# A change to a kernel

A Trainium2 kernel in raw Bass. Each change is traced through the code before it is run; then its result is given, and at the end why.

## The inputs

From the reference program:

~~~python
D_MODEL = 1024
BATCH = 1
SEQ = 256
DEPTH = 2
GRID_W = 64
CTX_LEN = 256
N_MIXERS = 4
N_MOD = 9
BLOCK_Q = 128
ROPE_BASE = 10000.0
EPS = 1e-6
NEG_INF = -1e30
D_FF = 2816
GQA_HEADS = 16
GQA_KV_HEADS = 4
GQA_HEAD_DIM = 64
GQA_WINDOW = 128
DIFF_HEADS = 8
DIFF_HEAD_DIM = 64
HGRN_HEADS = 8
HGRN_KEY_DIM = 128
HGRN_VAL_DIM = D_MODEL // HGRN_HEADS
HGRN_CHUNK = 64
MLA_HEADS = 16
MLA_Q_LORA = 256
MLA_KV_LORA = 256
MLA_NOPE = 64
MLA_ROPE = 32
MLA_V_DIM = 64
RET_HEADS = 4
RET_DK = 128
RET_DV = 128
RET_CHUNK = 128
RET_THETA = 10000.0
DIL_HEADS = 8
DIL_DH = 64
DIL_PATTERNS = ((128, 1), (512, 4), (2048, 16))
DIL_BLOCK = 128
ROPE_THETA = 500000.0
ROT_DIM = DIL_DH // 4
GLA_HEADS = 4
GLA_DK = (D_MODEL // 2) // GLA_HEADS
GLA_DV = D_MODEL // GLA_HEADS
GLA_LOWRANK = 16
GLA_TAU = 16.0
GLA_CHUNK = 64
FFN_HIDDEN = 2816
EVEN_IN = sum(EVEN_SIZES)
EVEN_MIX = RET_HEADS * RET_DV + DIL_HEADS * DIL_DH
GLA_IN = sum(GLA_SIZES)
GLA_MIX = GLA_HEADS * GLA_DV
def setup_inputs(seed=0):
    out = dict(first_inputs(seed))
    for name, value in second_inputs(seed + 1).items():
        if name != "x":
            out[name + "_2"] = value
    return out
def setup_inputs(seed=0):
    import zlib
    import numpy as np
    out = dict(_drawn_inputs(seed))
    spreads = {}
    factors = {'gqa_sinks': 8.0, 'diff_subln_w': 2.794, 'gla_b_a_2': 2.782}
    for name, (base, spread) in spreads.items():
        noise = np.random.default_rng([zlib.crc32(name.encode()), seed]).standard_normal(out[name].shape)
        drawn = base * np.exp(spread * noise) if base else spread * noise
        out[name] = jnp.asarray(drawn.astype(out[name].dtype))
    for name, factor in factors.items():
        out[name] = (out[name] * factor).astype(out[name].dtype)
    return out
~~~

## The kernel

This version passes the check below. Parts that the changes do not touch are left out, as marked.

~~~python
import math
from contextlib import ExitStack
import numpy as np
import concourse.bass as bass
from concourse import mybir
F32 = mybir.dt.float32
F32R = mybir.dt.float32r
U32 = mybir.dt.uint32
ACTF = mybir.ActivationFunctionType
ALU = mybir.AluOpType
AX = mybir.AxisListType
P = 128
S = 256
# ... lines 14 to 22 left out
H_GQA, KV_GQA, HD = 16, 4, 64
# ... lines 24 to 26 left out
H_GLA, GLA_DV, GLA_C, GLA_R = 4, 256, 64, 16
# ... lines 28 to 89 left out
class Gemm:
    def __init__(self, kind, iters, k, t, src, rhs=None, ready=None, dst=None, gate=None, hid0=0, i0=0, ada=None, scale=None):
# ... lines 92 to 97 stand in the diff
        self.order = [("w", b) for b in range(4)]
        self.down = kind == "res" and k == FT
# ... lines 100 to 107 left out
def build(nc, A):
    ctx = ExitStack()
    with ctx:
        def sem(name):
            return ctx.enter_context(nc.semaphore(name))
        def sb(name, shape, dt=F32, stack=ctx):
            return stack.enter_context(nc.sbuf_tensor(name, shape, dt))
        xT = sb("xT", [P, DT, 2 * S])
        XH = sb("XH", [P, DT, 2 * S], F32R)
        XL = sb("XL", [P, DT, 2 * S], F32R)
# ... lines 118 to 132 left out
        ones_e = sb("ones_e", [P, P])
        ones_1 = sb("ones_1", [P, P])
        ident = sb("ident", [P, P])
        sq = sb("sq", [P, 2, 2 * S])
        rstd = sb("rstd", [P, 2 * S])
        tn = sb("tn", [P, 2, 2 * S])
        sg = sb("sg", [P, 2, 2 * S])
        hf = tn
        eps = sb("eps", [P, 1])
        token = sb("token", [P, 16])
        root_seed = sb("root_seed", [P, 1])
# ... lines 144 to 164 left out
            *rope_t("d"), ("d_p", [P, 2, 2, 512], F32), ("d_pt", [P, 2, 512], F32), ("d_small", [P, 16, 8], F32))
        (r_proj, r_vn, r_o, l_o, r_rt, r_mask, r_dmask, r_sm, r_cos, r_sin, r_rot, l_cos, l_sin, l_rot, *l_att) = arena(
# ... lines 167 to 179 stand in the diff
        psum = ctx.enter_context(nc.psum_tensor("bank", [P, 8, 512], F32))
        bank = [psum[:, i, :] for i in range(8)]
# ... lines 182 to 212 left out
        tables = sem("tables")
# ... lines 214 to 261 left out
        def ffn(n, t, gate, wg, wu, wd, ada=((KH, None),)):
            ready, hid0, i0 = (lambda k: (n_low, n["h0"] + k + 1)), state["hid"], 0
            for iters, tile in ada:
                def src(i, kind, b, i0=i0):
                    return at((wg, wu)[b % 2], i * 2 + (2 * i0 + b // 2))
                add(Gemm("up", iters, DT, t, src, x_scaled if n["defer"] else x_in, ready, hid0=hid0, i0=i0, ada=tile,
                         scale=n if n["defer"] else None))
# ... lines 269 to 275 left out
        def proj(n, w, iters, t, dst, col0=0, groups=None, side=None):
            src = (lambda i, _, b: at(w, i * 4 + (col0 // P + b))) if groups is None else (
                lambda i, _, b: at(w, groups[i] * 4 + col0 // P + b))
            g = add(Gemm("proj", iters, DT, t, src,
                            x_scaled if n["defer"] else x_in, lambda k: (n_low, n["h0"] + k + 1), dst=dst,
                            scale=n if n["defer"] else None))
            g.tiles_at, g.side = groups, side or {}
            return g
        def tile_of(g, i, b):
            return g.tiles_at[i] * 4 + b if g.tiles_at else i * 4 + b
        def evicted(g, d):
            group, b = d // 4, d % 4
            i = g.tiles_at.index(group) if g.tiles_at else group
            return dve_bank if b % 2 else act_bank, 2 * (g.e0 + i) + 3 + b // 2
        def out_proj(w, t, ready, gate):
            return add(Gemm("res", 2, DT, t, lambda i, _, b: at(w, i * 4 + b),
                            x_in, ready, gate=gate))
        gate1 = lambda l, n: (lambda d, half: gates[:, l, n, bass.ds(d, 1), half:half + 1].rearrange("p o h -> p (o h)"))
        gate2 = lambda n: (lambda d, half: halves[:, n, bass.ds(d, 1)])
        mix_out = [sem(f"mix_out{m}") for m in range(4)]
        dil_out = sem("dil_out")
        mix_ready = [lambda k: (mix_out[0], k + 1), lambda k: (mix_out[1], k + 1),
                     lambda k: (mix_out[2], k + 1) if k < 4 else (dil_out, k - 3), lambda k: (mix_out[3], k + 1)]
        first_proj = {}
        def mixer(m, n, projs, w_out, t, gate):
# ... lines 301 to 307 stand in the diff
                    (2, 1): [("rope", 1)], (2, 3): [("rope", 2)]}
        DIFF_SIDE = {(0, 3): [("lam_in", 0)], (1, 1): [("lam", 0)], (2, 0): [("lam_out", 0)]}
        for j in range(4):
            DIFF_SIDE.setdefault((1, j), []).append(("rope", j))
            DIFF_SIDE.setdefault((2, j), []).append(("v", j))
# ... lines 313 to 318 stand in the diff
        A1 = ADA_FIRST + 4 * KH
        A2 = A1 + 4 * KH
        last = (2 * ADA_TILES - A2) // 4
# ... lines 322 to 335 left out
        for l in range(2):
            n = plain_norm("pre2", l)
            ffn(n, S, gate2(0), f"ffn_pre_w_gate_2{l}", f"ffn_pre_w_up_2{l}", f"ffn_pre_w_down_2{l}")
            n = plain_norm("mix2", l)
# ... lines 340 to 346 stand in the diff
        def four_on(g, i, j, after):
            if j + 4 < g.n:
# ... lines 349 to 361 left out
        def gqa_k(p, m):
            kv = p // 2
# ... lines 364 to 422 left out
        v_stored = [sem(f"v_stored{m}") for m in range(4)]
        kswap = sem("kswap")
        kswap_stored = sem("kswap_stored")
        def v_groups(m):
# ... lines 427 to 433 left out
            if m == 2:
                for t in range(2):
                    for tile0, c0 in ((8, 0), (24, 512)):
# ... lines 437 to 447 stand in the diff
            return values.rearrange("p (e n) -> p e n", e=2)
        class HeadNorm:
            def __init__(self, name, data, chunks, joined, gate, x0, out):
                self.data, self.chunks, self.joined, self.gate, self.x0, self.out = data, chunks, joined, gate, x0, out
                self.mean = sem(f"{name}_mean")
                self.centred = sem(f"{name}_centred")
                self.squared = sem(f"{name}_squared")
                self.var = sem(f"{name}_var")
                self.root = sem(f"{name}_root")
# ... lines 457 to 469 stand in the diff
            if kind == "gemm":
                seen = what
            if kind == "mix":
                last_proj[what] = seen
# ... lines 474 to 480 left out
        tables_at = {}
# ... lines 482 to 488 left out
        def _(sp):
# ... lines 490 to 562 left out
        def _(pe):
# ... lines 564 to 625 left out
            def gemm(g):
# ... lines 627 to 640 left out
                else:
                    with pe.Fori(1, g.iters) as i:
                        turn(i, False)
                if g.norm:
                    gathered[0] = g.norm
# ... lines 646 to 657 stand in the diff
                        pe.wait_ge(lam_exp, 1)
                    for j, blk in enumerate(blocks):
                        last = nc.tensor.transpose(bank[6 + n % 2][:, j * P:(j + 1) * P], blk, ident[:, :])
                    last.then_inc(v_turned[m], 1)
                elif what == "swap":
# ... lines 663 to 668 stand in the diff
            def rope_turn(m, n):
                src, tile, rot, _, _ = ropes[m][n]
                pe.wait_ge(tables, tables_at[m])
                for d in (tile, tile + 1):
                    pe.wait_ge(*evicted(rope_from(m, n), d))
# ... lines 674 to 684 left out
            def banks_free(g):
                pe.wait_ge(act_bank, 2 * (g.e0 + g.iters) + 2)
                pe.wait_ge(dve_bank, 2 * (g.e0 + g.iters) + 2)
                pe.wait_ge(res_done, g.r0 + 2)
# ... lines 689 to 694 left out
            def turn_v(m):
                for n, (blocks, _) in enumerate(v_groups(m)):
                    if n >= 2:
                        pe.wait_ge(v_stored[m], n - 1)
                    for j, blk in enumerate(blocks):
                        last = nc.tensor.transpose(bank[6 + n % 2][:, j * P:(j + 1) * P], blk, ident[:, :])
                    last.then_inc(v_turned[m], 1)
# ... lines 702 to 742 left out
            def head_norm(h):
                w = S if h.joined else 2 * S
                def stat(c, src, b, done):
                    if h.joined:
                        for e in range(2):
                            last = nc.tensor.matmul(bank[b][:, 0:S], ones_e[:, :], src[:, e, :], start=(e == 0), stop=(e == 1))
                    else:
                        last = nc.tensor.matmul(bank[b][:, 0:w], ones_e[:, :], src, start=True, stop=True)
                    last.then_inc(done, 1)
                for step in range(h.chunks + 1):
                    if step < h.chunks:
                        if step >= 2:
                            pe.wait_ge(h.centred, step - 1)
                        stat(step, h.data[:, 2 * step:2 * step + 2, :], step % 2, h.mean)
                    if step == 0:
                        continue
                    c = step - 1
                    pe.wait_ge(h.squared, c + 1)
                    if c >= 2:
                        pe.wait_ge(h.gated, c - 1)
                    stat(c, sq[:, c % 2, :].rearrange("p (e n) -> p e n", e=2), 2 + c % 2, h.var)
# ... lines 764 to 873 left out
            def mix2():
# ... lines 875 to 878 left out
                pe.wait_ge(v_stored[2], 4)
                pe.wait_ge(roped[2], len(ropes[2]))
                for h in range(H_RET):
# ... lines 882 to 887 left out
                    if h >= 2:
                        pe.wait_ge(mix_in[2], h - 1)
# ... lines 890 to 892 left out
                                     stop=True).then_inc(ret_o, 1)
                pe.wait_ge(mix_in[2], H_RET)
# ... lines 895 to 961 stand in the diff
                    gemm(what)
                elif kind == "norm":
                    norm_sums(what)
                elif kind == "mix":
                    mixes[what]()
        @block.scalar
        def _(act):
            count = [0]
            def link(ins):
                count[0] += 1
                ins.then_inc(act_self, 1)
                act.wait_ge(act_self, count[0])
            act.wait_ge(in_loaded, 48)
            act.wait_ge(setup_done, 1)
            nc.scalar.activation(csil[:, :, :], csil[:, :, :], ACTF.Silu).then_inc(csil_ready, 1)
            act.wait_ge(call_loaded, 16)
            nc.scalar.activation(c_all[:, :, :], c_all[:, :, :], ACTF.Silu).then_inc(call_ready, 1)
            def high(g, i, j):
# ... lines 980 to 984 left out
            def body(g, i, after):
                q = i * g.n + g.p0
                t = g.t
                for j, (kind, b) in enumerate(g.order):
# ... lines 989 to 991 left out
                    elif g.kind == "up" and b % 2 == 0:
                        act.wait_ge(piece_done, q + (j + 1))
                        nc.scalar.activation(sg[:, b // 2, 0:t], bank[b][:, 0:t], ACTF.Silu).then_inc(act_bank, 1)
                    if g.kind == "proj" and b % 2 == 0 and not g.scale:
                        act.wait_ge(piece_done, q + (j + 1))
                        nc.scalar.activation(g.dst[:, bass.ds(tile_of(g, i, b), 1), 0:t], bank[b][:, 0:t].rearrange("p (o n) -> p o n", o=1),
                                             ACTF.Copy).then_inc(act_bank, 1)
# ... lines 999 to 1008 left out
                    if g.kind == "up" and b == 3:
                        hidden(g, i, 1)
# ... lines 1011 to 1017 stand in the diff
                                         ACTF.Copy).then_inc(v_stored[m], 1)
# ... lines 1019 to 1027 stand in the diff
            def square(n, k):
                t = n["t"]
                act.wait_ge(res_done, x_ready(n, k))
                act.wait_ge(sq_sum, DT * n["i"] + (k if k > 1 else 0))
                nc.scalar.activation(sq[:, min(k, 1), 0:t], xT[:, k, 0:t], ACTF.Square).then_inc(sq_ready, 1)
            def hidden(g, i, half):
                f = i * 2 + (2 * g.i0 + half)
                act.wait_ge(dve_bank, 2 * (g.e0 + i) + (3 + half))
                nc.scalar.activation(HH[:, bass.ds(f, 1), 0:g.t], hf[:, half:half + 1, 0:g.t], ACTF.Copy).then_inc(hid_high, 1)
# ... lines 1037 to 1083 left out
            def store_v(m):
                for n, (_, dst) in enumerate(v_groups(m)):
                    act.wait_ge(v_turned[m], n + 1)
                    nc.scalar.activation(dst, bank[6 + n % 2][:, :].rearrange("p (g n) -> p g n", g=4), ACTF.Copy).then_inc(v_stored[m], 1)
# ... lines 1088 to 1168 left out
            def mix1():
                n = len(D_JOBS)
                for s in range(n + 5):
# ... lines 1172 to 1176 left out
                    if s < n:
# ... lines 1178 to 1180 left out
                        for m in range(2):
                            last = nc.scalar.activation(d_p[:, s % 2, m, :], bank[2 * (s % 2) + m], ACTF.Exp, bias=d_small[:, s, m:m + 1],
                                                        scale=HD ** -0.5, accum_out=d_small[:, s, 2 + m:3 + m])
# ... lines 1184 to 1186 left out
                    if s >= 5:
# ... lines 1188 to 1192 left out
                        nc.scalar.activation(sq[:, (i // 4) % 2, (i % 4) * P:(i % 4 + 1) * P], d_o[:, t, h * P:(h + 1) * P],
                                             ACTF.Square, accum_out=d_ss[:, t * 8 + h:t * 8 + h + 1]).then_inc(d_sem["squared"], 1)
                act.wait_ge(d_sem["squared"], n)
                nc.scalar.activation(d_ss[:, :], d_ss[:, :], ACTF.Sqrt, scale=1.0 / P, bias=eps[:, 0:1]).then_inc(dif_root, 1)
                for i in range(4):
                    act.wait_ge(dif_turned, i + 1)
                    nc.scalar.activation(XH[:, 2 * i:2 * i + 2, 0:S], bank[i][:, :].rearrange("p (e n) -> p e n", e=2), ACTF.Copy,
                                         scale=d_lw[:, 0:1]).then_inc(dif_high, 1)
            def mix2():
                store_v(2)
                for h in range(H_RET):
                    act.wait_ge(ret_o, h + 1)
                    nc.scalar.activation(r_o[:, h, :], bank[2 + h % 2][:, 0:256], ACTF.Copy).then_inc(mix_in[2], 1)
# ... lines 1206 to 1229 stand in the diff
                if kind == "gemm":
                    gemm(what)
                elif kind == "norm":
                    norm_act(what)
# ... lines 1234 to 1242 left out
        def _(dve):
            count = [0]
            def link(ins):
                count[0] += 1
                ins.then_inc(dve_self, 1)
                dve.wait_ge(dve_self, count[0])
# ... lines 1249 to 1260 left out
            def low(g, i, j):
# ... lines 1262 to 1330 left out
            def body(g, i, after):
                q, t = i * g.n + g.p0, g.t
                for j, (kind, b) in enumerate(g.order):
# ... lines 1334 to 1372 left out
                    if four_on(g, i, j, after):
                        low(*four_on(g, i, j, after))
                    if g.kind == "up" and g.ada is not None:
                        ada_dot(g, i, b)
                    if g.kind == "up" and b == 3:
# ... lines 1378 to 1384 stand in the diff
                            lam_out()
                if g.ada is not None:
                    ada_keep(g, i)
            def scaled_low(n, k):
                dve.wait_ge(n_high, n["h0"] + k + 1)
                nc.vector.scalar_tensor_tensor(out=XL[:, k, S:2 * S], in0=xT[:, k, 0:S], scalar=n["weight"](k, 0),
                                               in1=XH[:, k, S:2 * S].bitcast(F32), op0=ALU.mult, op1=ALU.subtract).then_inc(n_low, 1)
            def hidden_low(g, i, half):
                f = i * 2 + (2 * g.i0 + half)
                dve.wait_ge(hid_high, g.hid0 + f + 1)
                nc.vector.tensor_tensor(HL[:, bass.ds(f, 1), 0:g.t], hf[:, half:half + 1, 0:g.t],
                                        HH[:, bass.ds(f, 1), 0:g.t].bitcast(F32), ALU.subtract).then_inc(hid_low, 1)
# ... lines 1397 to 1503 left out
            def head_norm(h):
                def centre(c):
                    d = h.data[:, 2 * c:2 * c + 2, :]
                    dve.wait_ge(h.mean, c + 1)
                    nc.vector.tensor_tensor(d, d, stat_of(h, bank[c % 2][:, :]), ALU.subtract).then_inc(h.centred, 1)
                centre(0)
                for c in range(h.chunks):
                    if c + 1 < h.chunks:
                        centre(c + 1)
                    d = h.data[:, 2 * c:2 * c + 2, :]
                    r = tn[:, c % 2, 0:S if h.joined else 2 * S]
                    dve.wait_ge(h.sig, c + 1)
                    link(nc.vector.tensor_tensor(d, d, sg[:, c % 2, :].rearrange("p (e n) -> p e n", e=2), ALU.mult))
                    dve.wait_ge(h.root, c + 1)
                    link(nc.vector.reciprocal(r, r))
                    nc.vector.tensor_tensor(d, d, stat_of(h, tn[:, c % 2, :]), ALU.mult).then_inc(h.gated, 1)
                    dve.wait_ge(h.high, c + 1)
                    nc.vector.tensor_tensor(XL[:, h.x0 + 2 * c:h.x0 + 2 * c + 2, 0:S], d,
                                            XH[:, h.x0 + 2 * c:h.x0 + 2 * c + 2, 0:S].bitcast(F32), ALU.subtract).then_inc(h.out, 2)
            def rope(m, n):
                src, tile, _, _, sin = ropes[m][n]
                dve.wait_ge(tables, tables_at[m])
                dve.wait_ge(rot_done[m], n + 1)
                if n >= 2:
                    dve.wait_ge(roped[m], n - 1)
                rt = rope_tmp[m][:, n % 2, :].rearrange("p (e n) -> p e n", e=2)
                nc.vector.tensor_tensor(rt, bank[4 + n % 2].rearrange("p (e n) -> p e n", e=2),
                                        sin[:, :].rearrange("p (o n) -> p o n", o=1).to_broadcast([P, 2, S]),
                                        ALU.mult).then_inc(rot_read[m], 1)
                dve.wait_ge(rot_read[m], n + 1)
                dve.wait_ge(cos_done[m], n + 1)
                nc.vector.tensor_tensor(src[:, tile:tile + 2, 0:S], rt, rope_cos[m][:, n % 2, :].rearrange("p (e n) -> p e n", e=2),
                                        ALU.add).then_inc(roped[m], 1)
# ... lines 1537 to 1612 left out
            def mix1():
# ... lines 1614 to 1625 left out
                for i in range(4):
                    o = d_o[:, :, i * 256:i * 256 + 256].rearrange("p t (h n) -> p t h n", h=2)
                    inv = d_ss[:, :].rearrange("p (t h o) -> p t h o", t=2, o=1)[:, :, 2 * i:2 * i + 2, :]
                    nc.vector.tensor_tensor(o, o, inv.to_broadcast([P, 2, 2, P]), ALU.mult).then_inc(dif_scaled, 1)
                for i in range(4):
                    dve.wait_ge(dif_high, i + 1)
                    nc.vector.scalar_tensor_tensor(
                        out=XL[:, 2 * i:2 * i + 2, 0:S], in0=bank[i][:, :].rearrange("p (e n) -> p e n", e=2), scalar=d_lw[:, 0:1],
                        in1=XH[:, 2 * i:2 * i + 2, 0:S].bitcast(F32), op0=ALU.mult, op1=ALU.subtract).then_inc(mix_out[1], 2)
            def mix2():
                rotate(2)
                for h in range(H_RET):
                    dve.wait_ge(ret_scores, h + 1)
                    if h >= 2:
                        dve.wait_ge(ret_o, h - 1)
# ... lines 1641 to 1693 stand in the diff
                    if what.kind == "proj" and what is last_proj[3]:
                        nc.vector.memset(a_wr[:, :, :], 0.0).then_inc(gs["zero"], 1)
                    gemm(what)
                elif kind == "norm":
# ... lines 1698 to 1719 left out
    arrays["gla_w_in_2"] = tiled(gla_in[:, 0:3072], DT)
# ... lines 1721 to 1734 left out
    both = np.stack([np.asarray(inputs["c"]).reshape(-1), np.asarray(inputs["c_ctx"]).reshape(-1)])
# ... lines 1736 to 1753 left out
~~~

## The check

Each version is built for the chip and then run in the instruction-level simulator with its race detector on. The run must end, and the outputs must be finite and agree with the reference within bounds. A version can fail by a data race, a semaphore race, a deadlock, NaN or inf, wrong values, a read of memory that it has not written, or a refusal by the build. The simulator fills memory that was never written with NaN and refuses most reads of bytes that still belong to an earlier tile.

## Change 1, to the kernel above

~~~diff
--- before.py
+++ after.py
@@ -92,6 +92,7 @@
         self.scale = scale
         self.side = {}
         self.tiles_at = None
+        self.mix = None
         self.kind, self.iters, self.k, self.t, self.src, self.rhs, self.ready = kind, iters, k, t, src, rhs, ready
         self.dst, self.gate, self.hid0, self.i0 = dst, gate, hid0, i0
         self.ada = ada
@@ -167,13 +168,13 @@
             ("r_proj", [P, 28, S], F32), ("r_vn", [P, 2, 1024], F32), ("r_o", [P, 4, S], F32), ("l_o", [P, 2, 512], F32),
             ("r_rt", [P, 2, S], F32), ("r_mask", [P, 4, 384], F32), ("r_dmask", [P, 2, S], F32),
             ("r_sm", [P, 2, 384], F32), *rope_t("r"), *rope_t("l"), *att_tiles("l"))
-        (a_proj, a_vn, a_kn, a_o, a_la, a_zm, a_b, a_el, a_st, a_sm, a_sum, a_mask, a_low, a_w2, a_ba,
+        (a_proj, a_vn, a_kn, a_o, a_la, a_zm, a_b, a_el, a_st, a_sm, a_sum, a_mask, a_low, a_w2, a_ba, a_vm,
          a_wr, a_wh, a_wl) = arena(
             ("a_proj", [P, 24, S], F32), ("a_vn", [P, 2, 1024], F32), ("a_kn", [P, 2, 512], F32),
             ("a_o", [P, 8, S], F32), ("a_la", [P, 2, 512], F32), ("a_zm", [P, 2, 512], F32),
             ("a_b", [P, 4, S], F32), ("a_el", [P, 4, S], F32),
             ("a_st", [P, 2, 3, S], F32), ("a_sm", [P, 2, S], F32), ("a_sum", [P, P], F32), ("a_mask", [P, S], U32),
-            ("a_low", [GLA_R, S], F32), ("a_w2", [GLA_R, 512], F32), ("a_ba", [1, 512], F32),
+            ("a_low", [GLA_R, S], F32), ("a_w2", [GLA_R, 512], F32), ("a_ba", [1, 512], F32), ("a_vm", [P, 4, 2], F32),
             ("a_wr", [P, DT, P], F32), ("a_wh", [P, DT, P], F32R), ("a_wl", [P, DT, P], F32R))
         a_eb = a_zm[:, :, :].rearrange("p a (h n) -> p (a h) n", h=2)
         a_en = a_b
@@ -301,7 +302,7 @@
             steps.append(("mix_start", m))
             first_proj[m] = len(gemms)
             for w, iters, tt, dst, col0, *more in projs:
-                proj(n, w, iters, tt, dst, col0, *more)
+                proj(n, w, iters, tt, dst, col0, *more).mix = m
             steps.append(("mix", m))
             out_proj(w_out, t, mix_ready[m], gate)
         GQA_SIDE = {(1, 1): [("rope", 0), ("v", 0)], (1, 2): [("v", 1)], (1, 3): [("swap", 0), ("swap", 1)],
@@ -313,6 +314,12 @@
             DIFF_SIDE.setdefault((3, j), []).append(("v", 4 + j))
             if j > 0:
                 DIFF_SIDE[(3, j)].append(("rope", 3 + j))
+        GLA_SIDE = {(0, 2): [("wsplit", 0)], (1, 0): [("low", 0)], (1, 1): [("lowc", 0)], (1, 2): [("z", 0)],
+                    (1, 3): [("z", 1), ("znabs", 0)], (2, 0): [("znabs", 1)], (2, 1): [("softplus", 0)], (2, 3): [("la", 0)],
+                    (3, 0): [("sums", 0)], (3, 1): [("v", 0), ("b", 0)], (3, 2): [("v", 1), ("eb", 0), ("bd", 0)],
+                    (3, 3): [("en", 0), ("qt", 0)], (4, 0): [("v", 2), ("ko", 0)], (4, 1): [("v", 3), ("kt", 0)],
+                    (4, 2): [("kturn", 0), ("vc", 0)], (4, 3): [("vc", 1)], (5, 0): [("silu", 0), ("vc", 2)],
+                    (5, 1): [("silu", 1), ("vc", 3)], (5, 2): [("silu", 2)]}
         def derive(t0, t1):
             steps.append(("derive", (t0, t1)))
         steps.append(("first", None))
@@ -340,7 +347,7 @@
             if l == 0:
                 mixer(2, n, [("ab_w_in_2", 7, S, r_proj, 0)], "ab_w_out_2", S, gate2(1))
             else:
-                mixer(3, n, [("gla_w_in_2", 6, S, a_proj, 0)], "gla_w_out_2", S, gate2(1))
+                mixer(3, n, [("gla_w_in_2", 6, S, a_proj, 0, None, GLA_SIDE)], "gla_w_out_2", S, gate2(1))
             n = plain_norm("post2", l)
             ffn(n, S, gate2(0), f"ffn_post_w_gate_2{l}", f"ffn_post_w_up_2{l}", f"ffn_post_w_down_2{l}")
         plain_norm("final2", 0, "out")
@@ -437,11 +444,13 @@
                         out.append(([r_proj[:, tile0 + i, t * P:(t + 1) * P] for i in range(4)],
                                     r_vn[:, t, c0:c0 + 512].rearrange("p (g n) -> p g n", g=4)))
             if m == 3:
-                for t in range(2):
-                    for c0 in (0, 4):
+                for c0 in (0, 4):
+                    for t in range(2):
                         out.append(([a_proj[:, 8 + c0 + i, t * P:(t + 1) * P] for i in range(4)],
                                     a_vn[:, t, c0 * P:c0 * P + 512].rearrange("p (g n) -> p g n", g=4)))
             return out
+        def gla_kv(h, n):
+            return bank[h % 2][:, S:2 * S] if n == 1 else bank[2 + h % 2][:, n // 2 * S:(n // 2 + 1) * S]
         def stat_of(h, values):
             if h.joined:
                 return values[:, 0:S].rearrange("p (o n) -> p o n", o=1).to_broadcast([P, 2, S])
@@ -457,13 +466,13 @@
                 self.gated = sem(f"{name}_gated")
                 self.high = sem(f"{name}_high")
                 self.sig = sem(f"{name}_sig")
-        hn = {2: HeadNorm("rhn", r_o, 2, False, (r_proj, 12), 0, mix_out[2]),
-              3: HeadNorm("ahn", a_o, 4, True, (a_proj, 16), 0, mix_out[3])}
+        hn = {2: HeadNorm("rhn", r_o, 2, False, (r_proj, 12), 0, mix_out[2])}
         mix_in = [sem(f"mix_in{m}") for m in range(4)]
         ret_scores, ret_masked, ret_o = sem("ret_scores"), sem("ret_masked"), sem("ret_o")
         lam_prod, lam_sum, lam_exp = sem("lam_prod"), sem("lam_sum"), sem("lam_exp")
         gs = {n: sem("gla_" + n) for n in ("wsplit", "low", "lowc", "z", "znabs", "ln", "la", "b", "bs", "eb", "qt", "kt", "bd", "el",
-                                           "ko", "kturn", "kstore", "sc", "sm", "kv", "st", "zero", "o")}
+                                           "ko", "kturn", "kstore", "sc", "sm", "kv", "st", "zero", "o", "vc", "silu", "sq", "og", "var", "root",
+                                           "on", "high")}
         last_proj = {}
         seen = None
         for kind, what in steps:
@@ -646,12 +655,16 @@
                     if not g.norm["defer"]:
                         gathered_sum(g.norm)
             def side(g, what, n):
-                m = 0 if g is last_proj[0] else 1
+                m = g.mix
                 if what == "rope":
                     rope_turn(m, n)
                 elif what == "v":
                     blocks, _ = v_groups(m)[n]
-                    pe.wait_ge(*evicted(g, (10 if m == 0 else 8) + n))
+                    if m == 3:
+                        for d in range(4):
+                            pe.wait_ge(*evicted(g, 8 + 4 * (n // 2) + d))
+                    else:
+                        pe.wait_ge(*evicted(g, (10 if m == 0 else 8) + n))
                     if n >= 2:
                         pe.wait_ge(v_stored[m], n - 1)
                     if m == 1 and n == 1:
@@ -663,6 +676,14 @@
                     pe.wait_ge(roped[0], 1)
                     pe.wait_ge(v_stored[0], n + 1)
                     nc.tensor.matmul(bank[6 + n][:, :], g_swap[:, :], g_proj[:, 8 + n, :], start=True, stop=True).then_inc(kswap, 1)
+                elif what == "low":
+                    gla_low()
+                elif what == "z":
+                    gla_z(n)
+                elif what == "sums":
+                    gla_sums()
+                elif what == "kturn":
+                    gla_k_turn()
                 elif what == "lam":
                     pe.wait_ge(lam_prod, 1)
                     nc.tensor.matmul(bank[7][:, 0:2], ones_1[0:64, :], d_lw[0:64, 8:10], start=True, stop=True).then_inc(lam_sum, 1)
@@ -895,67 +916,84 @@
                 head_norm(hn[2])
                 pe.wait_ge(hn[2].gated, 2)
                 attention(dil)
-            def mix3():
-                pe.wait_ge(tables, tables_at[3])
-                banks_free(last_proj[3])
+            def gla_low():
                 pe.wait_ge(gs["wsplit"], 1)
                 for k in range(DT):
                     nc.tensor.matmul(bank[4][:, 0:S], a_wh[:, k, :], XH[:, k, S:2 * S], start=(k == 0), stop=False)
                     nc.tensor.matmul(bank[4][:, 0:S], a_wh[:, k, :], XL[:, k, S:2 * S], start=False, stop=False)
                     last = nc.tensor.matmul(bank[4][:, 0:S], a_wl[:, k, :], XH[:, k, S:2 * S], start=False, stop=(k == DT - 1))
                 last.then_inc(gs["low"], 1)
+            def gla_z(t):
+                pe.wait_ge(tables, tables_at[3])
                 pe.wait_ge(gs["lowc"], 1)
-                for t in range(2):
-                    nc.tensor.matmul(bank[t][:, :], a_low[:, t * P:(t + 1) * P], a_w2[:, :], start=True, stop=False)
-                    nc.tensor.matmul(bank[t][:, :], ones_1[0:1, :], a_ba[:, :], start=False, stop=True).then_inc(gs["z"], 1)
-                turn_v(3)
+                nc.tensor.matmul(bank[6 + t][:, :], a_low[:, t * P:(t + 1) * P], a_w2[:, :], start=True, stop=False)
+                nc.tensor.matmul(bank[6 + t][:, :], ones_1[0:1, :], a_ba[:, :], start=False, stop=True).then_inc(gs["z"], 1)
+            def gla_sums():
                 pe.wait_ge(gs["la"], 1)
                 for h in range(H_GLA):
                     for t in range(2):
                         c0 = (h % 2) * S + t * P
-                        last = nc.tensor.matmul(bank[2 + h // 2][:, c0:c0 + P], a_la[:, t, h * P:(h + 1) * P], a_sum[:, :],
+                        last = nc.tensor.matmul(bank[4 + h // 2][:, c0:c0 + P], a_la[:, t, h * P:(h + 1) * P], a_sum[:, :],
                                                 start=True, stop=True)
                 last.then_inc(gs["b"], 1)
-                pe.wait_ge(v_stored[3], 4)
+            def gla_k_turn():
+                pe.wait_ge(gs["bs"], 1)
                 pe.wait_ge(gs["ko"], 1)
                 for t in range(2):
                     for h in range(H_GLA):
-                        last = nc.tensor.transpose(bank[6 + t][:, h * P:(h + 1) * P], a_el[:, h, t * P:(t + 1) * P], ident[:, :])
+                        last = nc.tensor.transpose(bank[4 + t][:, h * P:(h + 1) * P], a_el[:, h, t * P:(t + 1) * P], ident[:, :])
                     last.then_inc(gs["kturn"], 1)
+            def gla_state_products(h):
+                if h >= 2:
+                    pe.wait_ge(gs["sm"], h - 1)
+                    pe.wait_ge(gs["st"], 3 * (h - 1))
+                if h % 2 == 0:
+                    pe.wait_ge(gs["vc"], h + 2)
+                for t in range(2):
+                    last = nc.tensor.matmul(bank[h % 2][:, t * P:(t + 1) * P], a_proj[:, 4 + h, t * P:(t + 1) * P],
+                                            a_proj[:, h, t * P:(t + 1) * P], start=True, stop=True)
+                last.then_inc(gs["sc"], 1)
+                for n in range(3):
+                    b0 = (n % 2) * 64
+                    nc.tensor.matmul(gla_kv(h, n), a_kn[b0:b0 + 64, n // 2, h * P:(h + 1) * P],
+                                     a_vn[b0:b0 + 64, n // 2, h * 256:(h + 1) * 256], start=True, stop=True).then_inc(gs["kv"], 1)
+            def gla_out(h):
+                pe.wait_ge(gs["sm"], h + 1)
+                pe.wait_ge(gs["st"], 3 * h + 3)
+                if h >= 2:
+                    pe.wait_ge(gs["sq"], h - 1)
+                    pe.wait_ge(gs["og"], h - 1)
+                o = bank[4 + h % 2]
+                for e in range(2):
+                    v0 = h * 256 + e * P
+                    for t in range(2):
+                        nc.tensor.matmul(o[:, e * 256 + t * P:e * 256 + (t + 1) * P], a_vn[:, t, v0:v0 + P],
+                                         a_sm[:, h % 2, t * P:(t + 1) * P], start=(e == 0 and t == 0), stop=False)
+                    for n in range(1, 4):
+                        c0 = e * 256 + n * 64
+                        last = nc.tensor.matmul(o[:, c0:c0 + 64], a_st[:, h % 2, n - 1, e * P:(e + 1) * P],
+                                                a_proj[:, h, n * 64:(n + 1) * 64], start=False, stop=(e == 1 and n == 3))
+                last.then_inc(gs["o"], 1)
+            def gla_var(h):
+                pe.wait_ge(gs["sq"], h + 1)
+                if h >= 2:
+                    pe.wait_ge(gs["root"], h - 1)
+                for e in range(2):
+                    last = nc.tensor.matmul(bank[6 + h % 2][:, 0:S], ones_e[:, :], sq[:, h % 2, e * S:(e + 1) * S], start=(e == 0),
+                                            stop=(e == 1))
+                last.then_inc(gs["var"], 1)
+            def mix3():
+                banks_free(last_proj[3])
+                pe.wait_ge(gs["qt"], 1)
+                pe.wait_ge(gs["kt"], 1)
                 pe.wait_ge(gs["kstore"], 2)
-                for h in range(H_GLA):
-                    if h >= 2:
-                        pe.wait_ge(gs["sm"], h - 1)
-                    pe.wait_ge(gs["bs"], 1)
-                    pe.wait_ge(gs["qt"], 1)
-                    pe.wait_ge(gs["kt"], 1)
-                    for t in range(2):
-                        last = nc.tensor.matmul(bank[h % 2][:, t * P:(t + 1) * P], a_proj[:, 4 + h, t * P:(t + 1) * P],
-                                                a_proj[:, h, t * P:(t + 1) * P], start=True, stop=True)
-                    last.then_inc(gs["sc"], 1)
-                    if h >= 1:
-                        pe.wait_ge(gs["st"], 3 * h)
-                    for n in range(3):
-                        b0 = (n % 2) * 64
-                        nc.tensor.matmul(bank[2 + n][:, 0:256], a_kn[b0:b0 + 64, n // 2, h * P:(h + 1) * P],
-                                         a_vn[b0:b0 + 64, n // 2, h * 256:(h + 1) * 256], start=True, stop=True).then_inc(gs["kv"], 1)
-                    pe.wait_ge(gs["sm"], h + 1)
-                    pe.wait_ge(gs["st"], 3 * h + 3)
-                    if h >= 2:
-                        pe.wait_ge(mix_in[3], h - 1)
-                    o = bank[6 + h % 2]
-                    for e in range(2):
-                        v0 = h * 256 + e * P
-                        for t in range(2):
-                            nc.tensor.matmul(o[:, e * 256 + t * P:e * 256 + (t + 1) * P], a_vn[:, t, v0:v0 + P],
-                                             a_sm[:, h % 2, t * P:(t + 1) * P], start=(e == 0 and t == 0), stop=False)
-                        for n in range(1, 4):
-                            c0 = e * 256 + n * 64
-                            last = nc.tensor.matmul(o[:, c0:c0 + 64], a_st[:, h % 2, n - 1, e * P:(e + 1) * P],
-                                                    a_proj[:, h, n * 64:(n + 1) * 64], start=False, stop=(e == 1 and n == 3))
-                    last.then_inc(gs["o"], 1)
-                pe.wait_ge(mix_in[3], H_GLA)
-                head_norm(hn[3])
+                for s in range(H_GLA + 2):
+                    if s < H_GLA:
+                        gla_state_products(s)
+                    if 1 <= s <= H_GLA:
+                        gla_out(s - 1)
+                    if s >= 2:
+                        gla_var(s - 2)
             mixes = [mix0, mix1, mix2, mix3]
             for kind, what in steps:
                 if kind == "gemm":
@@ -1011,7 +1049,7 @@
                     for item in g.side.get((i, j), []) if g.side else []:
                         side(g, *item)
             def side(g, what, n):
-                m = 0 if g is last_proj[0] else 1
+                m = g.mix
                 if what == "v":
                     act.wait_ge(v_turned[m], n + 1)
                     nc.scalar.activation(v_groups(m)[n][1], bank[6 + n % 2].rearrange("p (g n) -> p g n", g=4),
@@ -1019,9 +1057,31 @@
                 elif what == "swap":
                     act.wait_ge(kswap, n + 1)
                     nc.scalar.activation(g_ks[:, n, :], bank[6 + n], ACTF.Copy).then_inc(kswap_stored, 1)
+                elif what == "softplus":
+                    act.wait_ge(gs["znabs"], 2)
+                    link(nc.scalar.activation(a_la[:, :, :], a_la[:, :, :], ACTF.Exp))
+                    nc.scalar.activation(a_la[:, :, :], a_la[:, :, :], ACTF.Ln, bias=ones_1[:, 0:1]).then_inc(gs["ln"], 1)
+                elif what == "eb":
+                    act.wait_ge(gs["bs"], 1)
+                    nc.scalar.activation(a_eb[:, :, :], a_b[:, :, :], ACTF.Exp).then_inc(gs["eb"], 1)
+                elif what == "en":
+                    act.wait_ge(gs["bd"], 1)
+                    nc.scalar.activation(a_el[:, :, :], a_el[:, :, :], ACTF.Exp).then_inc(gs["el"], 1)
+                    nc.scalar.activation(a_en[:, :, :], a_b[:, :, :], ACTF.Exp, scale=-1.0).then_inc(gs["eb"], 1)
+                elif what == "kturn":
+                    for t in range(2):
+                        act.wait_ge(gs["kturn"], t + 1)
+                        nc.scalar.activation(a_kn[:, t, :], bank[4 + t][:, :], ACTF.Copy).then_inc(gs["kstore"], 1)
+                elif what == "silu":
+                    gla_silu(n)
                 elif what == "lam":
                     act.wait_ge(lam_sum, 1)
                     nc.scalar.activation(d_lw[:, 10:12], bank[7][:, 0:2], ACTF.Exp).then_inc(lam_exp, 1)
+            def gla_silu(h):
+                gate = a_proj[:, 16 + 2 * h:18 + 2 * h, :]
+                for e in range(2):
+                    act.wait_ge(*evicted(last_proj[3], 16 + 2 * h + e))
+                nc.scalar.activation(gate, gate, ACTF.Silu).then_inc(gs["silu"], 1)
             def scaled_high(n, k):
                 act.wait_ge(res_done, x_ready(n, k))
                 nc.scalar.activation(XH[:, k, S:2 * S], xT[:, k, 0:S], ACTF.Copy, scale=n["weight"](k, 0)).then_inc(n_high, 1)
@@ -1206,24 +1266,25 @@
                 head_norm(hn[2])
                 attention(dil)
             def mix3():
-                store_v(3)
-                act.wait_ge(gs["znabs"], 2)
-                link(nc.scalar.activation(a_la[:, :, :], a_la[:, :, :], ACTF.Exp))
-                nc.scalar.activation(a_la[:, :, :], a_la[:, :, :], ACTF.Ln, bias=ones_1[:, 0:1]).then_inc(gs["ln"], 1)
-                act.wait_ge(gs["bs"], 1)
-                nc.scalar.activation(a_eb[:, :, :], a_b[:, :, :], ACTF.Exp).then_inc(gs["eb"], 1)
-                act.wait_ge(gs["bd"], 1)
-                nc.scalar.activation(a_en[:, :, :], a_b[:, :, :], ACTF.Exp, scale=-1.0).then_inc(gs["eb"], 1)
-                nc.scalar.activation(a_el[:, :, :], a_el[:, :, :], ACTF.Exp).then_inc(gs["el"], 1)
-                for t in range(2):
-                    act.wait_ge(gs["kturn"], t + 1)
-                    nc.scalar.activation(a_kn[:, t, :], bank[6 + t][:, :], ACTF.Copy).then_inc(gs["kstore"], 1)
-                for h in range(H_GLA):
-                    act.wait_ge(gs["o"], h + 1)
-                    nc.scalar.activation(a_o[:, 2 * h:2 * h + 2, :], bank[6 + h % 2][:, :].rearrange("p (e n) -> p e n", e=2),
-                                         ACTF.Copy).then_inc(mix_in[3], 1)
-                act.wait_ge(mix_in[3], H_GLA)
-                head_norm(hn[3])
+                gla_silu(3)
+                nc.scalar.activation(root_seed[:, :], eps[:, :], ACTF.Sqrt)
+                for s in range(1, H_GLA + 3):
+                    if s <= H_GLA:
+                        h = s - 1
+                        act.wait_ge(gs["o"], h + 1)
+                        if h >= 2:
+                            act.wait_ge(gs["var"], h - 1)
+                        nc.scalar.activation(sq[:, h % 2, :], bank[4 + h % 2], ACTF.Square).then_inc(gs["sq"], 1)
+                    if 2 <= s <= H_GLA + 1:
+                        h = s - 2
+                        act.wait_ge(gs["var"], h + 1)
+                        if h >= 2:
+                            act.wait_ge(gs["on"], h - 1)
+                        nc.scalar.activation(tn[:, h % 2, 0:S], bank[6 + h % 2][:, 0:S], ACTF.Sqrt, bias=eps[:, 0:1]).then_inc(gs["root"], 1)
+                    if s >= 3:
+                        h = s - 3
+                        act.wait_ge(gs["on"], h + 1)
+                        nc.scalar.activation(XH[:, 2 * h:2 * h + 2, 0:S], a_o[:, 2 * h:2 * h + 2, :], ACTF.Copy).then_inc(gs["high"], 1)
             mixes = [mix0, mix1, mix2, mix3]
             turn = [1]
             for kind, what in steps:
@@ -1378,7 +1439,9 @@
                         hidden_low(g, i, 1)
                     for what, n in g.side.get((i, j), []) if g.side else []:
                         if what == "rope":
-                            rope(0 if g is last_proj[0] else 1, n)
+                            rope(g.mix, n)
+                        elif what in gla_steps:
+                            gla_steps[what](n)
                         elif what == "lam_in":
                             lam_in()
                         elif what == "lam_out":
@@ -1641,53 +1704,89 @@
                     nc.vector.tensor_tensor(r_sm[:, h % 2, :], bank[h % 2][:, 0:384], r_mask[:, h, :], ALU.mult).then_inc(ret_masked, 1)
                 head_norm(hn[2])
                 attention(dil)
-            def mix3():
+            def gla_wsplit(_):
                 dve.wait_ge(tables, tables_at[3])
                 link(nc.vector.tensor_copy(a_wh[:, :, :], a_wr[:, :, :]))
                 nc.vector.tensor_tensor(a_wl[:, :, :], a_wr[:, :, :], a_wh[:, :, :].bitcast(F32), ALU.subtract).then_inc(gs["wsplit"], 1)
+            def gla_lowc(_):
                 dve.wait_ge(gs["low"], 1)
                 nc.vector.tensor_tensor(a_low[:, :], bank[4][0:GLA_R, 0:S], rstd[0:GLA_R, 0:S], ALU.mult).then_inc(gs["lowc"], 1)
                 nc.vector.memset(ones_e[:, :], 1.0 / GLA_DV)
                 nc.vector.memset(a_sm[:, :, :], 0.0)
-                for t in range(2):
-                    dve.wait_ge(gs["z"], t + 1)
-                    nc.vector.tensor_scalar(a_zm[:, t, :], bank[t][:, :], 0.0, None, ALU.min)
-                    link(nc.vector.tensor_scalar(a_la[:, t, :], bank[t][:, :], -1.0, None, ALU.mult))
-                    nc.vector.tensor_tensor(a_la[:, t, :], a_la[:, t, :], bank[t][:, :], ALU.min).then_inc(gs["znabs"], 1)
+            def gla_znabs(t):
+                dve.wait_ge(gs["z"], t + 1)
+                nc.vector.tensor_scalar(a_zm[:, t, :], bank[6 + t][:, :], 0.0, None, ALU.min)
+                link(nc.vector.tensor_scalar(a_la[:, t, :], bank[6 + t][:, :], -1.0, None, ALU.mult))
+                nc.vector.tensor_tensor(a_la[:, t, :], a_la[:, t, :], bank[6 + t][:, :], ALU.min).then_inc(gs["znabs"], 1)
+            def gla_la(_):
                 dve.wait_ge(gs["ln"], 1)
                 nc.vector.tensor_tensor(a_la[:, :, :], a_zm[:, :, :], a_la[:, :, :], ALU.subtract).then_inc(gs["la"], 1)
+            def gla_b(_):
                 dve.wait_ge(gs["b"], 1)
-                for i in range(2):
-                    last = nc.vector.tensor_copy(a_b[:, 2 * i:2 * i + 2, :], bank[2 + i][:, :].rearrange("p (h n) -> p h n", h=2))
-                last.then_inc(gs["bs"], 1)
+                nc.vector.tensor_copy(a_b[:, :, :], psum[:, 4:6, :].rearrange("p b (h n) -> p (b h) n", h=2)).then_inc(gs["bs"], 1)
+            def gla_bd(_):
                 dve.wait_ge(gs["bs"], 1)
                 b3 = a_b[:, :, :].rearrange("p h (c n) -> p (h c) n", n=GLA_C)
                 e3 = a_el[:, :, :].rearrange("p h (c n) -> p (h c) n", n=GLA_C)
                 nc.vector.tensor_tensor(e3, b3[:, :, GLA_C - 1:GLA_C].to_broadcast([P, 16, GLA_C]), b3, ALU.subtract).then_inc(gs["bd"], 1)
-                q, k = a_proj[:, 0:4, :], a_proj[:, 4:8, :]
+            def gla_qt(_):
+                q = a_proj[:, 0:4, :]
                 dve.wait_ge(gs["eb"], 1)
                 nc.vector.scalar_tensor_tensor(out=q, in0=q, scalar=P ** -0.5, in1=a_eb[:, :, :], op0=ALU.mult, op1=ALU.mult).then_inc(gs["qt"], 1)
+            def gla_ko(_):
                 dve.wait_ge(gs["el"], 1)
-                nc.vector.tensor_tensor(a_el[:, :, :], k, a_el[:, :, :], ALU.mult).then_inc(gs["ko"], 1)
+                nc.vector.tensor_tensor(a_el[:, :, :], a_proj[:, 4:8, :], a_el[:, :, :], ALU.mult).then_inc(gs["ko"], 1)
+            def gla_kt(_):
+                k = a_proj[:, 4:8, :]
                 dve.wait_ge(gs["eb"], 2)
                 dve.wait_ge(gs["ko"], 1)
                 nc.vector.tensor_tensor(k, k, a_en[:, :, :], ALU.mult).then_inc(gs["kt"], 1)
-                for h in range(H_GLA):
-                    dve.wait_ge(gs["sc"], h + 1)
-                    if h >= 2:
-                        dve.wait_ge(gs["o"], h - 1)
-                    nc.vector.copy_predicated(a_sm[:, h % 2, :], a_mask[:, :], bank[h % 2][:, 0:S]).then_inc(gs["sm"], 1)
-                    for n in range(3):
-                        dve.wait_ge(gs["kv"], 3 * h + n + 1)
-                        if n == 0:
-                            nc.vector.tensor_copy(a_st[:, h % 2, 0, :], bank[2][:, 0:256]).then_inc(gs["st"], 1)
-                        else:
-                            dve.wait_ge(gs["st"], 3 * h + n)
-                            c0 = n * GLA_C + GLA_C - 1
-                            nc.vector.scalar_tensor_tensor(out=a_st[:, h % 2, n, :], in0=a_st[:, h % 2, n - 1, :],
-                                                           scalar=a_eb[:, h, c0:c0 + 1], in1=bank[2 + n][:, 0:256],
-                                                           op0=ALU.mult, op1=ALU.add).then_inc(gs["st"], 1)
-                head_norm(hn[3])
+            def gla_vc(n):
+                v = a_vn[:, n % 2, 512 * (n // 2):512 * (n // 2) + 512].rearrange("p (h n) -> p h n", h=2)
+                mean = a_vm[:, n, :]
+                dve.wait_ge(v_stored[3], n + 1)
+                link(nc.vector.tensor_reduce(mean, v, AX.X, ALU.add))
+                link(nc.vector.tensor_scalar(mean, mean, 1.0 / GLA_DV, None, ALU.mult))
+                nc.vector.tensor_tensor(v, v, mean.rearrange("p (h o) -> p h o", o=1).to_broadcast([P, 2, GLA_DV]),
+                                        ALU.subtract).then_inc(gs["vc"], 1)
+            gla_steps = {"wsplit": gla_wsplit, "lowc": gla_lowc, "znabs": gla_znabs, "la": gla_la, "b": gla_b, "bd": gla_bd,
+                         "qt": gla_qt, "ko": gla_ko, "kt": gla_kt, "vc": gla_vc}
+            def mix3():
+                for s in range(H_GLA + 3):
+                    if s < H_GLA:
+                        h = s
+                        dve.wait_ge(gs["sc"], h + 1)
+                        if h >= 2:
+                            dve.wait_ge(gs["o"], h - 1)
+                        nc.vector.copy_predicated(a_sm[:, h % 2, :], a_mask[:, :], bank[h % 2][:, 0:S]).then_inc(gs["sm"], 1)
+                        for n in range(3):
+                            dve.wait_ge(gs["kv"], 3 * h + n + 1)
+                            if n == 0:
+                                nc.vector.tensor_copy(a_st[:, h % 2, 0, :], gla_kv(h, n)).then_inc(gs["st"], 1)
+                            else:
+                                dve.wait_ge(gs["st"], 3 * h + n)
+                                c0 = n * GLA_C + GLA_C - 1
+                                nc.vector.scalar_tensor_tensor(out=a_st[:, h % 2, n, :], in0=a_st[:, h % 2, n - 1, :],
+                                                               scalar=a_eb[:, h, c0:c0 + 1], in1=gla_kv(h, n),
+                                                               op0=ALU.mult, op1=ALU.add).then_inc(gs["st"], 1)
+                    if 1 <= s <= H_GLA:
+                        h = s - 1
+                        dve.wait_ge(gs["o"], h + 1)
+                        dve.wait_ge(gs["silu"], h + 1)
+                        nc.vector.tensor_tensor(a_o[:, 2 * h:2 * h + 2, :], bank[4 + h % 2].rearrange("p (e n) -> p e n", e=2),
+                                                a_proj[:, 16 + 2 * h:18 + 2 * h, :], ALU.mult).then_inc(gs["og"], 1)
+                    if 2 <= s <= H_GLA + 1:
+                        h = s - 2
+                        d, root = a_o[:, 2 * h:2 * h + 2, :], tn[:, h % 2, 0:S]
+                        dve.wait_ge(gs["root"], h + 1)
+                        link(nc.vector.reciprocal(root, root))
+                        nc.vector.tensor_tensor(d, d, root.rearrange("p (o n) -> p o n", o=1).to_broadcast([P, 2, S]),
+                                                ALU.mult).then_inc(gs["on"], 1)
+                    if s >= 3:
+                        h = s - 3
+                        dve.wait_ge(gs["high"], h + 1)
+                        nc.vector.tensor_tensor(XL[:, 2 * h:2 * h + 2, 0:S], a_o[:, 2 * h:2 * h + 2, :],
+                                                XH[:, 2 * h:2 * h + 2, 0:S].bitcast(F32), ALU.subtract).then_inc(mix_out[3], 2)
             mixes = [mix0, mix1, mix2, mix3]
             for kind, what in steps:
                 if kind == "gemm":
~~~

### Trace

1. The diff, in order.
- `Gemm`: new `self.mix`, set by `proj(...).mix = m`.
- Arena: new `a_vm` [P,4,2], 32 bytes per partition.
- `GLA_SIDE`: moves the GLA preparation into the projection at (i, j), with i 0..5 and j 0..3.
- `v_groups(3)`: column group outermost, t inner.
- `gla_kv`: n=1 in bank h%2 columns 256:512; n=0 and n=2 in the two halves of bank 2+h%2.
- `hn[3]` removed; new semaphores `vc silu sq og var root on high`.
- PE: `low` in bank 4, `z` in 6/7, `sums` in 4/5, `kturn` in 4/5; pipelined state products, outputs (banks 4/5) and variances (6/7).
- ACT: side steps, then Square, Sqrt and high copies in `mix3`.
- DVE: side steps, centring of v, then the pipelined `mix3`.

2. Plumbing. `proj(n, w, iters, tt, dst, col0, *more)` receives `None, GLA_SIDE` as `groups, side`, matching its signature. `proj` returns `g`, so `.mix = m` works and sided projections of mixers 0 and 1 still get 0 and 1. The unrolling of sided gemms is in left-out lines.

3. Can the side steps deadlock?
- PE `low` at (1,0) waits `wsplit`, done by DVE at (0,2) after `tables`. The order of the table loads is left out.
- `z` at (1,2) and (1,3) waits `lowc`, DVE (1,1). `znabs` at (1,3) and (2,0) follows; ACT `softplus` at (2,1) waits 2; DVE `la` at (2,3) waits `ln`.
- PE `sums` (3,0) waits `la`; DVE `b` (3,1); ACT `eb` (3,2); DVE `bd` (3,2); ACT `en` (3,3); DVE `qt` (3,3), `ko` (4,0), `kt` (4,1); PE and ACT `kturn` (4,2).

Each wait names a step at the same or an earlier position, and the same-position pairs run one way. No cycle appears.

4. Are tiles evicted before use? `v` 0 at (3,1) waits `evicted(g, 8..11)`, group 2, thresholds up to 2*(e0+2)+4, which is the end of iteration 2. `v` 2 at (4,0) waits tiles 12..15, group 3. `silu` 2 at (5,2) waits tiles 20 and 21, b=0 and b=1 of iteration 5, evicted at (5,0) and (5,1). `silu` 3 stands in `mix3`. These close on `act.wait_ge(*evicted(last_proj[3], 16 + 2 * h + e))` and the PE loop over `d`.

5. Aliases: `a_eb` is `a_zm` and `a_en` is `a_b`. `eb` overwrites `a_zm` after `gla_la` read it, through la, b and bs. `en` overwrites `a_b` after `act.wait_ge(gs["bd"], 1)`, when the DVE reader is finished. `ko` reads k before `kt` changes it, by `dve.wait_ge(gs["ko"], 1)`.

6. Centring. Group n holds t = n%2 and heads 2(n//2) and 2(n//2)+1, which `gla_vc` uses. `mean` [P,2] is written by a linked reduce, then scaled, before its read. Output is linear in v, so a v centred over its 256 values gives a centred output. Products wait `vc` >= 2 for h=0 and >= 4 for h=2. Variance sums both halves with `ones_e` at 1/256. The arithmetic agrees.

7. Side-step PSUM. Bank 4: `low`, read by `lowc`; `sums` comes after `la`, hence after that read; `kturn` after `bs`. Banks 6/7: z is read by `znabs`, which precedes `la`, and PE waited for `la` at (3,0) before `v` at (3,1). From n=2 the `v_stored` wait separates turns. `gla_b` reads banks 4 and 5 only after the last sum's increment. Exclusive use holds here.

8. `mix3`, h=0, PE: two score matmuls into `bank[0][:, 0:256]`, the last incrementing `sc` to 1. The next PE instructions, with no wait between, are n=0 into bank 2 columns 0:256, n=1 into bank 0 columns 256:512, and n=2 into bank 2 columns 256:512. DVE does `dve.wait_ge(gs["sc"], h + 1)` and then `copy_predicated(..., bank[h % 2][:, 0:S])`.

Does anything hold the n=1 write until that read ends? `pe.wait_ge(gs["sm"], h - 1)` exists only for h >= 2 and concerns head h-2. Nothing orders PE's write of bank 0 against DVE's read of bank 0. The bytes are disjoint, but the Trainium skill's PSUM page states that two engines on one bank and quadrant collide even at disjoint columns.

9. The same for bank 2: DVE copies `gla_kv(0, 0)` once `kv` reaches 1, while PE may be writing n=2 into the other half. The removed code gave n=0,1,2 the separate banks 2, 3 and 4.

10. Output, h=0: PE increments `o` to 1. ACT waits `gs["o"]` and runs Square on `bank[4]`; DVE waits `gs["o"]` and `gs["silu"]` and multiplies from `bank[4]`. Neither waits on the other: `og` and `sq` are waited on by PE, not between these two. The PSUM page lists ScalarE-read against VectorE-read in one bank × quadrant as a collision too. The removed code had only ACT read the output bank, copying it to `a_o`.

11. The remaining `mix3` waits. Head 2 on DVE waits `o` >= 1 before overwriting `a_sm` and `a_st` slot 0. `gla_out(2)` waits `sq` and `og` >= 1 before bank 4. `gla_var(2)` waits `root` >= 1 before bank 6. ACT's root for h=2 waits `on` >= 1 before reusing `tn`. PE at s=2 needs sm 2 and st 6 from DVE s=1, and DVE's `root` 1 comes after PE's var(0). No cycle. `mix_out[3]` rises by 2 four times, to 8, as `mix_ready[3]` expects.

12. Weighing. Order, counts and arithmetic hold. What stands is unordered sharing of a PSUM bank: first bank 0, the head-0 score read against the n=1 state write, then bank 2, then the ACT and DVE reads of banks 4 and 5. No schedule excludes these, since no wait exists. Bytes never overlap between a reader and a writer there, so values would stay right if the check looked only at bytes; that is the remaining chance of a pass. The forecast is a data race by PSUM bank conflict.

Verdict before the run: it fails with a data race (chance of passing: 30 in 100).

### Result

The version failed with a data race.

~~~text
PsumBankConflict: PSUM bank conflict (core 0): DVE READ(bank) and the earlier PE WRITE(bank) both use PSUM bank 0, partitions 0-31, and nothing orders them: the earlier instruction is PE instruction #14720 and engine DVE is only synchronized with PE instructions through #14718.
Prior Instruction I-11916 :  PE Matmult out=[dt.float32@bank_set+256:[[4096, 128], [1, 256]]] in=[dt.float32@a_vn_set+131072:[[2048, 64], [1, 256]], dt.float32@a_kn_set+65536:[[1024, 64], [1, 128]]] start_tensor_calc=True stop_tensor_calc=True tile_size=(64, 128) tile_position=(64, 0)  update:S[gla_kv]++1
Current Instruction I-19628 : DVE CopyPredicated wait:S[gla_sc]>=1 out=[dt.float32@a_sm_set:[[512, 128], [1, 256]]] in=[dt.uint32@a_mask_set:[[256, 128], [1, 256]], dt.float32@bank_set:[[4096, 128], [1, 256]]]  update:S[gla_sm]++1
~~~

## Trying a fix

Step 8 found this. PE #14720 is head 0's n=1 product in bank 0, columns 256:512; DVE's CopyPredicated waits only `gla_sc`>=1, which orders PE through #14718. Steps 9 and 10 name the same slip in banks 2/3 and 4/5; all are mended.

~~~diff
--- before.py
+++ after.py
@@ -955,4 +955,8 @@
                 last.then_inc(gs["sc"], 1)
                 for n in range(3):
+                    if n == 1:
+                        pe.wait_ge(gs["sm"], h + 1)
+                    if n == 2:
+                        pe.wait_ge(gs["st"], 3 * h + 1)
                     b0 = (n % 2) * 64
                     nc.tensor.matmul(gla_kv(h, n), a_kn[b0:b0 + 64, n // 2, h * P:(h + 1) * P],
@@ -1774,4 +1778,5 @@
                         dve.wait_ge(gs["o"], h + 1)
                         dve.wait_ge(gs["silu"], h + 1)
+                        dve.wait_ge(gs["sq"], h + 1)
                         nc.vector.tensor_tensor(a_o[:, 2 * h:2 * h + 2, :], bank[4 + h % 2].rearrange("p (e n) -> p e n", e=2),
                                                 a_proj[:, 16 + 2 * h:18 + 2 * h, :], ALU.mult).then_inc(gs["og"], 1)
~~~

PE now writes n=1 after the score read (`sm` h+1) and n=2 after the n=0 copy (`st` 3h+1); DVE reads each output bank after ACT's Square. The added waits could close a cycle, but DVE's step for head h needs only PE's earlier steps plus head h's `sc` and first `kv`, and Square needs no `og` of its own head. A fault hidden behind the first, or one in left-out lines, remains the main risk. Chance of passing: 80 in 100.

The patched version passed the check.

The pass confirms the patch as a whole; no hunk was tested alone, and it was not run on a chip. It cures the fault, giving up the overlap of the `n=1` and `n=2` writes with DVE's reads and of DVE's output read with ACT's Square, which could instead wait for `og`. Step 9 names only bank 2 and step 10 only bank 4; bank 5 comes in step 12, and bank 3 follows from `2 + h % 2`. "needs only" holds up to `st` 3h+1; the later updates also wait `dve.wait_ge(gs["kv"], 3 * h + n + 1)`.

## Why change 1 failed

The deciding rule is in the Trainium skill's PSUM page: two engines on one bank and quadrant collide even at disjoint columns. The old code put the states in `bank[2 + n]`, away from the score bank, and let only ACT read an output bank. A run on a chip could go wrong: where the two accesses overlap in time, that page gives `PSUM_COLLISION`, status 1004 and mostly wrong read data.

The trace in hindsight. The forecast was right, by the true cause. Step 8 decided it.

The result settles step 12's doubt: the check judges by bank, though bytes do not overlap. Step 9's bank 2 pair and step 10's ACT and DVE reads of bank 4 were never run as failures; the message names neither. The patched version orders both: `pe.wait_ge(gs["st"], 3 * h + 1)` puts the n=2 write after the n=0 copy, and `dve.wait_ge(gs["sq"], h + 1)` puts DVE's read after ACT's Square.

Step 2's unrolling of sided projections and step 3's table loads rested on left-out lines.

To carry over. When a change packs two matmul results into halves of one PSUM bank, or gives a bank a second reading engine, check that each access is ordered by waits, direct or through other engines and in one direction or the other, against every other engine's access to that bank in the same 32-partition quadrant, not only against those to the same columns.
